# A change to a kernel

A Trainium2 kernel in raw Bass. Each change is traced through the code before it is run; then its result is given, and at the end why.

## The inputs

From the reference program:

~~~python
D_MODEL = 1024
BATCH = 1
SEQ = 128
DEPTH = 2
DEC_BATCH = 1
DEC_SEQ = 512
PAST_LEN = 128
GRID_W = 64
CHUNK = 128
EPS = 1e-6
GMLP_GROUPS = 4
GMLP_W = 256
CONV_W = 256
CONV_K = 31
RET_HEADS = 4
RET_DK = 64
RET_DV = 64
RET_W = RET_HEADS * RET_DV
MLA_HEADS = 4
MLA_Q_LORA = 192
MLA_KV_LORA = 128
MLA_NOPE = 64
MLA_ROPE = 32
MLA_V = 64
MLA_W = MLA_HEADS * MLA_V
MIX_W = GMLP_W + CONV_W + RET_W + MLA_W
ROPE_THETA = 10000.0
N_EXPERTS = 16
EXPERT_FF = 1024
EC_CAPACITY = 2
IN_SIZES = (GMLP_W, GMLP_W, CONV_W, CONV_W, RET_HEADS * RET_DK, RET_HEADS * RET_DK, RET_W, RET_W, RET_W, MLA_Q_LORA, MLA_KV_LORA, MLA_ROPE)
IN_W = sum(IN_SIZES)
F32 = jnp.float32
kernel_name = 'hybrid_prefix_diffusion_trunk'
~~~

The reference program's inputs, by name, type and shape:

~~~text
x_prompt: float32 [1, 128, 1024]
x_sample: float32 [1, 512, 1024]
cache_mla_ckv: float32 [1, 2, 128, 128]
cache_mla_kpe: float32 [1, 2, 128, 32]
state_ret: float32 [1, 2, 2, 4, 64, 64]
c: float32 [1, 1024]
c_ctx: float32 [1024]
w_mod: float32 [2, 1024, 6144]
b_mod: float32 [2, 6144]
norm1_g: float32 [2, 1024]
w_in: float32 [2, 1024, 2656]
sg_norm_g: float32 [2, 256]
sg_w: float32 [2, 4, 128, 128]
sg_b: float32 [2, 4, 128]
conv_w: float32 [2, 31, 256]
conv_b: float32 [2, 256]
conv_ln_g: float32 [2, 256]
conv_ln_b: float32 [2, 256]
conv_pw: float32 [2, 256, 256]
ret_decay_f: float32 [2, 4]
ret_decay_b: float32 [2, 4]
ret_gn_g: float32 [2, 256]
q_norm_g: float32 [2, 192]
w_uq: float32 [2, 192, 384]
kv_norm_g: float32 [2, 128]
w_ukv: float32 [2, 128, 512]
w_out: float32 [2, 1024, 1024]
norm2_g: float32 [2, 1024]
router: float32 [2, 1024, 16]
w_gate: float32 [2, 16, 1024, 1024]
w_up: float32 [2, 16, 1024, 1024]
w_down: float32 [2, 16, 1024, 1024]
final_norm_g: float32 [1024]
~~~

## The kernel

This version passes the check below. Parts that the changes do not touch are left out, as marked.

~~~python
from contextlib import ExitStack
import concourse.bass as bass
from concourse import mybir
import numpy as np
F32 = mybir.dt.float32
U32 = mybir.dt.uint32
ALU = mybir.AluOpType
ACT = mybir.ActivationFunctionType
AX = mybir.AxisListType
P = 128
D = 1024
KD = D // P
DEPTH = 2
TS, TP = 4, 1
NT = TS + TP
CTX = TS
NTOK = NT * P
NKEY = NTOK + P
SAMPLE, PROMPT = TS * P, TP * P
HEADS = 4
GW = 256
# ... lines 22 to 25 left out
CVAL = CROW - 2 * PAD
CPROMPT = SAMPLE + 2 * PAD
QL, KL, ROPE, NOPE, QK = 192, 128, 32, 64, 96
MLA_IN = QL + KL + ROPE
EXPERTS, FF = 16, 1024
KF = FF // P
CAPS, CAPP = 64, 16
HALFW = 512
QW = 256
STRIP = 32
SLOTS = CAPS + STRIP
GROWS = CAPS + CAPP
# ... lines 38 to 46 left out
NSTREAM = 3
# ... lines 48 to 170 left out
LAST = EXPERTS - 1
# ... lines 172 to 181 left out
def spans(sizes):
    out, at = {}, 0
# ... lines 184 to 192 left out
START = 1
class Jobs:
    def __init__(self, jobs, moe, per_expert, done, out, ahead=0):
        self.at = {j: i for i, j in enumerate(jobs)}
# ... lines 197 to 207 left out
    def claim(self, pe, l, job, e=0):
        pe.wait_ge(self.out_sem[self.buf(job)], START + self.half(l, job, e))
    def finish(self, ins):
        ins.then_inc(self.done_sem, 1)
    def wait(self, eng, l, job, e=0):
        eng.wait_ge(self.done_sem, START + self.full(l, job, e) + 1)
    def take(self, ins, job):
        ins.then_inc(self.out_sem[self.buf(job)], 1)
    def taken(self, eng, l, job, e=0):
        eng.wait_ge(self.out_sem[self.buf(job)], START + self.half(l, job, e) + 1)
    def layers_taken(self, eng, l):
        for s in self.out_sem:
            eng.wait_ge(s, START + l * (self.layer // 2) + self.ahead // 2)
    def layers_done(self, eng, l):
        eng.wait_ge(self.done_sem, START + l * self.layer + self.ahead)
    def start(self, eng):
        for s in (self.done_sem, *self.out_sem):
            eng.sem_inc(s, START)
class Chain:
    def __init__(self, eng, sem, per_layer):
        self.eng, self.sem, self.per_layer = eng, sem, per_layer
        self.base, self.n = 0, 0
    def start_layer(self, l, before=0):
# ... lines 231 to 243 left out
def build(nc, io):
    ctx = ExitStack()
    with ctx:
        def sb(name, n):
            return ctx.enter_context(nc.sbuf_tensor(name, [P, n], F32))[:, :]
        def sem(name):
            return ctx.enter_context(nc.semaphore(name))
        def carve(region, at, *dims, parts=(0, P)):
            n = int(np.prod(dims))
            v = region[parts[0]:parts[1], at:at + n]
            names = " ".join(f"d{i}" for i in range(len(dims)))
            return v.rearrange(f"p ({names}) -> p {names}", **{f"d{i}": d for i, d in enumerate(dims)}) if len(dims) > 1 else v
# ... lines 256 to 261 left out
        h_r = sb("ht", KD * NTOK)
# ... lines 263 to 272 left out
        def con(name, *dims, parts=(0, P)):
            return carve(con_r, CAT[name][0], *(dims or (CONSTS[name],)), parts=parts)
        ident, mean_w = con("ident"), con("mean")
# ... lines 276 to 315 left out
        qhT = carve(ring_r, LAT0, HEADS, NTOK, parts=(0, QK))
# ... lines 317 to 351 left out
        g1b = carve(h_r, 0, 2, D)
        qTd = carve(h_r, 2 * D, 2, NG, SAMPLE)
        otmp = carve(h_r, 2 * D, 2, HALFW)
        sret = carve(h_r, 2 * D + 2 * NG * SAMPLE, TS, 2, NG, NOPE)
# ... lines 356 to 362 left out
        moe_at = [0]
        def moe(*dims, parts=(0, P)):
            at = moe_at[0]
            moe_at[0] += int(np.prod(dims))
            assert moe_at[0] <= KD * NTOK
            return carve(h_r, at, *dims, parts=parts)
        g2l, g2q = moe(HALFW), moe(QW)
        ye, yep = moe(HALFW), moe(QW)
        xT = moe(KD, SLOTS)
        HIDDEN0 = moe_at[0]
# ... lines 373 to 385 stand in the diff
        token_no = xn_r[:, CTX * D:CTX * D + SAMPLE]
        last_lat = xn_r[:, CTX * D + SAMPLE:CTX * D + 2 * SAMPLE]
        rows_h = nc.dram_tensor("moe_rows", (NTOK, D), F32, kind="Internal").ap()
        sums_h = nc.dram_tensor("moe_sums", (NTOK + DUMMY, D), F32, kind="Internal").ap()
        psW = ctx.enter_context(nc.psum_tensor("wide", [P, 2, 1024], F32))[:, :, :]
        psT = ctx.enter_context(nc.psum_tensor("turned", [P, 2, 512], F32))[:, :, :]
        psN = ctx.enter_context(nc.psum_tensor("narrow", [P, 2, 512], F32))[:, :, :]
        W = Jobs(W_JOBS, 0, 0, sem("wide_done"), [sem("wide_out0"), sem("wide_out1")])
        T = Jobs(T_JOBS, T_MOE, T_EXPERT, sem("turned_done"), [sem("turned_out0"), sem("turned_out1")])
        N = Jobs(N_JOBS, 0, 0, sem("narrow_done"), [sem("narrow_out0"), sem("narrow_out1")])
        s_consts, s_cond = sem("consts_landed"), sem("cond_landed")
        s_x = [sem(f"x_landed{t}") for t in range(NT)]
# ... lines 398 to 403 stand in the diff
        s_slot = [sem(f"slot_landed{i}") for i in range(RING)]
        s_gu_used, s_dn_used = sem("gateup_used"), sem("down_used")
        s_cond_ready, s_passed = sem("cond_ready"), sem("waits_passed")
        s_dve = sem("vector_step")
        s_mixed = sem("spatial_out")
        s_unit_sq, s_ss, s_rstd, s_xn_act = sem("unit_squares"), sem("squares_added"), sem("rstd_ready"), sem("xn_by_scalar")
# ... lines 410 to 433 left out
        s_silu, s_hm, s_ye, s_yep = sem("silu_ready"), sem("hidden_ready"), sem("latent_rows_out"), sem("context_rows_out")
# ... lines 435 to 437 left out
        def bank(R, job, rows=P):
            return {id(W): psW, id(T): psT, id(N): psN}[id(R)][0:rows, R.buf(job), :]
# ... lines 440 to 443 left out
        def value_parts(j):
            if j == LAST_VALUES:
                dst, n = yT[:, 3 * NG:4 * NG, SAMPLE:NTOK], NG
            else:
                c, t = divmod(j, TS)
                dst, n = yT[:, 3 * NG + c:3 * NG + c + 1, t * P:(t + 1) * P], 1
            o = bank(N, f"pv.{j}")
            return dst, *(o[:, i * n * P:(i + 1) * n * P].rearrange("p (c n) -> p c n", c=n) for i in range(2))
        def sum_job(t, c):
            return COMBINED + 2 * TURNED_TILES.index(t) + c
        def context_part(c, i):
            return bank(T, sum_job(CTX, c))[:, 0:QW] if i == 0 else psW[:, 0, c * HALFW:c * HALFW + QW]
# ... lines 456 to 464 left out
        def _(sp):
            for R, _jobs in RINGS:
                R.start(sp)
            for s in (s_silu, s_hm, s_ye, s_yep):
                sp.sem_inc(s, START)
# ... lines 470 to 472 left out
            for t in range(NT):
                src = io["x_prompt"][0] if t == CTX else io["x_sample"][0, t * P:(t + 1) * P]
                sp.dma_start(x[:, t, :], src).then_inc(s_x[t], 16)
            sp.wait_ge(s_consts, 16)
            def load_head(l, u):
                slot = u - NSTREAM
                sp.wait_ge(s_gu_used, l * EXPERTS * KD + 2 * (slot // 2) + 2)
                settle(sp)
                sp.dma_start(ring[:, slot], mod_part(l, u)).then_inc(s_head[slot], 16)
# ... lines 482 to 489 left out
            def load_unit(l, n):
# ... lines 491 to 498 left out
                if kind == "mod":
                    dst = stream[:, n % NSTREAM].rearrange("p k n -> p (k n)").rearrange("p (k n) -> p k n", k=2)
                    sp.dma_start(dst, mod_part(l, which)).then_inc(s_unit[n % NSTREAM], 16)
# ... lines 502 to 504 left out
                src = {"in": in_h, "out": out_h}[kind][bass.ds(l, 1), :, :, lo:lo + w]
                sp.dma_start(stream[:, n % NSTREAM, :, 0:w], src.rearrange("l p k n -> (l p) k n")).then_inc(s_unit[n % NSTREAM], 16)
            def load_params(l):
                sp.dma_start(par_r[:, NGAIN:], io["params"][bass.ds(l, 1), :, NGAIN:].rearrange("l p n -> (l p) n")).then_inc(s_params, 16)
            def load_gains(l):
                sp.dma_start(par_r[:, 0:NGAIN], io["params"][bass.ds(l, 1), :, 0:NGAIN].rearrange("l p n -> (l p) n")).then_inc(s_gains, 16)
            def load_slot(l, e, slot):
                weights, pair = (io[("w_gate", "w_up")[slot % 2]], slot // 2) if slot < KD else (io["w_down"], slot - KD)
                src = weights[bass.ds(l, 1), bass.ds(e, 1), 2 * P * pair:2 * P * (pair + 1), :]
                sp.dma_start(ring[:, slot].rearrange("p r n -> p (r n)"), src.rearrange("l e (p r) n -> (l e p) (r n)", r=2)).then_inc(s_slot[slot], 16)
            def load_second(l, e, j):
                src = io["w_down"][bass.ds(l, 1), bass.ds(e, 1), 2 * P * j:2 * P * (j + 1), :]
                sp.dma_start(second[:, j].rearrange("p r n -> p (r n)"), src.rearrange("l e (p r) n -> (l e p) (r n)", r=2)).then_inc(s_second[j], 16)
# ... lines 518 to 530 left out
            def layer(l, more):
                for n in range(NSTREAM + 2, NUNIT):
                    load_unit(l, n)
                    if n == UNITS.index(("out", NSTREAM - 1)):
                        T.wait(sp, l, f"ro.{CTX}.1")
                        settle(sp)
                        src = out_h[bass.ds(l, 1), :, :, NSTREAM * GW:(NSTREAM + 1) * GW]
                        sp.dma_start(out3, src.rearrange("l p k n -> (l p) k n")).then_inc(s_out3, 16)
# ... lines 539 to 580 left out
                sp.wait_ge(s_dn_used, (l * EXPERTS + LAST) * 4)
                sp.wait_ge(s_added, 16 * LAST * l + 16 * LAST)
                settle(sp)
                for t in range(NT):
                    if t == CTX:
                        sp.wait_ge(s_ctx_added, 16 * LAST * l + 16 * LAST)
# ... lines 587 to 610 left out
            for t in range(NT):
                sp.wait_ge(s_y[t], 1)
                dst = io["y_prompt"][0] if t == CTX else io["y_sample"][0, t * P:(t + 1) * P]
                sp.dma_start(dst, xn[:, t, :]).then_inc(s_ystored, 16)
            sp.wait_ge(s_ystored, NT * 16)
        @block.tensor
        def _(pe):
# ... lines 618 to 736 left out
            def latents(l):
# ... lines 738 to 744 left out
                rows = [ctxt[:, t, :] for t in range(TS)] + [cache, ctxt[:, CTX, :]]
# ... lines 746 to 911 left out
            def retention(l):
# ... lines 913 to 915 left out
                for t in range(NT):
# ... lines 917 to 919 left out
                    for d in dirs:
                        for c in range(NG):
                            for half in range(2):
                                h = 2 * c + half
                                at = (d * NG + c) * 64
# ... lines 925 to 997 left out
            def tile_logits(l, i):
# ... lines 999 to 1006 left out
                at = t * EXPERTS if s_ else 0
# ... lines 1008 to 1044 left out
            def pick_prompt_rows(l):
# ... lines 1046 to 1048 left out
                for k in range(KD):
                    ins = mm(bank(T, "sel.x")[:, k * CAPP:(k + 1) * CAPP], rows_[:, k // 2, k % 2, :], prompt_sel, start=True, stop=True)
                T.finish(ins)
            def first_context_gate_up(l):
# ... lines 1053 to 1057 left out
                for k in range(KD):
# ... lines 1059 to 1061 left out
                    for w in range(2):
                        for q in range(4):
                            ins = mm(o[q * STRIP:(q + 1) * STRIP, w * QW:(w + 1) * QW], xT[:, k, CAPS:SLOTS],
                                     gate_up(k, w)[:, q * QW:(q + 1) * QW], start=(k == 0 and w == 0), stop=(k == KD - 1 and w == 1))
                W.finish(ins)
            def turn_first_context_hidden(l):
# ... lines 1068 to 1070 left out
                for j in range(QW // P):
                    ins = nc.tensor.transpose(bank(T, "ht0")[:, j * P:(j + 1) * P], hmp[:, j * P:(j + 1) * P], ident)
                T.finish(ins)
            def first_context_down(l):
                T.taken(pe, l, "ht0")
                N.claim(pe, l, "dn0")
                for k in range(KF):
                    if k % 2 == 0:
                        pe.wait_ge(s_slot[KD + k // 2], (DOWN_FIRST * l + 1) * 16)
                    q_, j = divmod(k, QW // P)
                    for q in range(4):
                        ins = mm(bank(N, "dn0")[q * STRIP:(q + 1) * STRIP, 0:QW], hmpT[:, j, q_ * STRIP:(q_ + 1) * STRIP], ring[:, KD + k // 2, k % 2, q * QW:(q + 1) * QW],
                                 start=(k == 0), stop=(k == KF - 1))
                N.finish(ins)
            def router_bias(l):
# ... lines 1086 to 1093 left out
                for s_ in range(2):
                    ins = mm(bank(N, "bias")[:, s_ * EXPERTS:(s_ + 1) * EXPERTS], ident[0:2, s_:s_ + 1].broadcast_to([2, P]), bias_rows[0:2, :], start=True, stop=True)
                N.finish(ins)
            def choose(l, which):
# ... lines 1098 to 1102 left out
                o = bank(T, "afft.s", 2 * STRIP)
                transposes(l, "afft.s", [(o[:, n * P:(n + 1) * P], aff[:, 2 * n:2 * n + 2, :].rearrange("p a e -> p (a e)")) for n in range(2)])
            def turn_tables(l):
                pe.wait_ge(s_chosen, l + 1)
                T.claim(pe, l, "tables")
                settle(pe)
                o = bank(T, "tables")
# ... lines 1110 to 1116 stand in the diff
                W.claim(pe, l, "g2.s")
                o = bank(W, "g2.s")
                for k in range(KD):
                    ins = nc.tensor.transpose(o[:, k * P:(k + 1) * P], modT[:, 5 * KD + k, 1:2].broadcast_to([P, P]), ident)
                W.finish(ins)
            def prompt_g2(l):
                W.claim(pe, l, "g2.p")
                o = bank(W, "g2.p")
                for j in range(QW // P):
                    for q in range(4):
                        col = modT[:, 5 * KD + q * (QW // P) + j, 0:1].broadcast_to([P, STRIP])
                        ins = mm(o[q * STRIP:(q + 1) * STRIP, j * P:(j + 1) * P], col, ident, start=True, stop=True)
                W.finish(ins)
            def turn_rows_in(l, e, ahead):
                pe.wait_ge(s_rows, (l * EXPERTS + e + ahead) * 16 + 16)
                for i in range(T_EXPERT):
# ... lines 1133 to 1136 left out
                    for k in range(4):
                        ins = nc.tensor.transpose(bank(T, job)[:, k * GROWS:(k + 1) * GROWS], rows[:, (4 * i + k) * P:(4 * i + k + 1) * P], ident[0:GROWS, 0:GROWS])
# ... lines 1139 to 1141 left out
            def latent_gate_up(m, first=False):
                for k in range(KD):
# ... lines 1144 to 1146 left out
                    for w in range(2):
                        for h in range(2):
                            ins = mm(psW[h * 64:(h + 1) * 64, 0, w * HALFW:(w + 1) * HALFW], xT[:, k, 0:CAPS], gate_up(k, w)[:, h * HALFW:(h + 1) * HALFW], start=(k == 0), stop=(k == KD - 1))
# ... lines 1150 to 1153 left out
            def context_gate_up(l, m, first_of_loop=False, turn=False):
                if not first_of_loop:
                    pe.wait_ge(s_hT, hidden_no(l, m - 1, 1))
                for k in range(KD):
                    for w in range(2):
                        for q in range(4):
                            ins = mm(psW[q * STRIP:(q + 1) * STRIP, 1, w * QW:(w + 1) * QW], xT[:, k, CAPS:SLOTS],
                                     gate_up(k, w)[:, q * QW:(q + 1) * QW], start=(k == 0 and w == 0), stop=(k == KD - 1 and w == 1))
# ... lines 1162 to 1167 stand in the diff
                for j in range(n):
                    ins = nc.tensor.transpose(dst[:, j * P:(j + 1) * P], src[:, j * P:(j + 1) * P], ident)
                ins.then_inc(s_turned, 1)
            def down_first(count):
                return lambda k: ring[:, KD + k // 2, k % 2, :], s_slot[KD:RING], count
            def down_second(count):
                return lambda k: second[:, k // 2, k % 2, :], s_second, count
            def latent_down(l, m, down, first=False, turn=False):
                pe.wait_ge(s_hT, hidden_no(l, m, 0, first))
                pe.wait_ge(s_ye, START + m)
                weights, landed, count = down
                for k in range(KF):
                    if k % 2 == 0:
                        pe.wait_ge(landed[k // 2], count * 16)
                    h_, j = divmod(k, HALFW // P)
                    for c in range(2):
                        ins = mm(psN[c * 64:(c + 1) * 64, 0, :], hmT[:, j, h_ * 64:(h_ + 1) * 64], weights(k)[:, c * HALFW:(c + 1) * HALFW], start=(k == 0), stop=(k == KF - 1))
# ... lines 1185 to 1187 left out
                        continue
                    if k == KF - 1:
                        ins.then_inc(s_lat_down, 1)
                    if turn and k == TURN_AFTER:
                        turn_hidden(l, m, 1)
            def context_down(l, m, down, blocks=range(KF)):
                pe.wait_ge(s_hT, hidden_no(l, m, 1))
                pe.wait_ge(s_yep, START + m)
                weights = down[0]
                for k in blocks:
                    q_, j = divmod(k, QW // P)
                    for q in range(4):
                        ins = mm(psW[q * STRIP:(q + 1) * STRIP, 1, HALFW:HALFW + QW], hmpT[:, j, q_ * STRIP:(q_ + 1) * STRIP], weights(k)[:, q * QW:(q + 1) * QW],
# ... lines 1201 to 1206 stand in the diff
                    T.taken(pe, l, i)
                latent_gate_up(m, True)
                turn_rows_in(l, 0, 1)
                turn_hidden(l, m, 0, True)
                N.taken(pe, l, "dn0")
                latent_down(l, m, down_first(DOWN_FIRST * l + 1), first=True)
            def expert(l, e, down, earlier):
                m = l * EXPERTS + e
                for i in range(T_EXPERT):
                    T.taken(pe, l, i, e)
                latent_gate_up(m)
                context_gate_up(l, m, first_of_loop=earlier is None)
                if earlier:
                    context_down(l, m - 1, earlier)
# ... lines 1221 to 1226 stand in the diff
                for i in range(T_EXPERT):
                    T.taken(pe, l, i, LAST)
                latent_gate_up(m)
                context_down(l, m - 1, earlier)
                context_gate_up(l, m, turn=True)
                latent_down(l, m, down, turn=True)
                context_down(l, m, down, range(KF // 2))
                pe.wait_ge(s_ye, START + m + 1)
# ... lines 1235 to 1238 left out
                pe.wait_ge(s_yep, START + m + 1)
                combine_context(l)
            def combine_latent(l, tiles):
                for t in tiles:
                    for c in range(2):
# ... lines 1244 to 1251 left out
                        mm(psW[:, 0, c * HALFW:(c + 1) * HALFW], sel, ye[p, :], start=True, stop=True).then_inc(s_odd_summed, 1)
            def combine_context(l):
# ... lines 1254 to 1256 left out
                for i in range(2):
                    for c in range(2):
                        q = 2 * c + i
                        p = slice(q * STRIP, (q + 1) * STRIP)
                        ins = mm(context_part(c, i), last_con[p, :], yep[p, :], start=True, stop=True)
# ... lines 1262 to 1265 left out
            for l in range(DEPTH):
                unit_no[0] = 0
                pe.wait_ge(s_ye, START + EXPERTS * l)
                for s in STEPS:
                    kind, _, arg = s.partition(":")
                    if kind == "norm1":
                        pe.wait_ge(s_yep, START + EXPERTS * l)
# ... lines 1273 to 1359 left out
        def _(act):
# ... lines 1361 to 1364 left out
            def norm_std(n):
                act.wait_ge(s_ss, n + 1)
                A(std, ss, ACT.Sqrt, scale=1.0 / D, bias=con("eps")).then_inc(s_std, 1)
# ... lines 1368 to 1423 left out
            def decays(l):
                A(lgt[:, 0, :], par("dec"), ACT.Exp, scale=float(np.log(2.0))).then_inc(s_dexp, 1)
# ... lines 1426 to 1458 left out
            def scales_out(l, j):
                dst, _, scales_ = value_parts(j)
                N.wait(act, l, f"pv.{j}")
                A(dst, scales_, ACT.Identity).then_inc(s_scales_out, 1)
# ... lines 1463 to 1473 left out
            for l in range(DEPTH):
                for s in STEPS:
# ... lines 1476 to 1485 left out
                    elif kind == "in":
# ... lines 1487 to 1499 left out
                        elif arg in ("u", "rq", "rk"):
                            dst = dict(u=uT, rq=qT, rk=kT)[arg]
# ... lines 1502 to 1507 left out
                        elif arg == "vg":
                            rows_out(l, "vg", vg)
                            act.wait_ge(s_vss, l + 1)
                            A(vstd, vss, ACT.Sqrt, scale=1.0 / GW, bias=con("eps")).then_inc(s_vstd, 1)
# ... lines 1512 to 1515 left out
                        if arg == "mla":
                            act.wait_ge(s_mss, l + 1)
                            A(mstd[:, 0, :], mss[:, 0, :], ACT.Sqrt, scale=1.0 / QL, bias=con("eps"))
                            A(mstd[:, 1, :], mss[:, 1, :], ACT.Sqrt, scale=1.0 / KL, bias=con("eps")).then_inc(s_mstd, 1)
                    elif kind == "latents":
                        act.wait_ge(s_lat, l + 1)
                        act.dma_start(io["new_ckv"][0, bass.ds(l, 1)].rearrange("l p n -> (l p) n"), ctxt[:, CTX, 0:KL]).then_inc(s_ctx_out, 16)
                        act.dma_start(io["new_kpe"][0, bass.ds(l, 1)].rearrange("l p n -> (l p) n"), ctxt[:, CTX, KL:KL + ROPE]).then_inc(s_ctx_out, 16)
# ... lines 1524 to 1530 left out
                        for i, (lo, hi) in enumerate(((0, 512), (512, NKEY))):
                            src = bank(T, f"kpe.{i}")[NOPE:QK, 0:hi - lo].unsqueeze(1).broadcast_to([ROPE, HEADS, hi - lo])
                            out(T, l, f"kpe.{i}", khT[NOPE:QK, :, lo:hi], src)
                    elif kind == "mla_q":
                        for j, n in enumerate((2, 2, 1)):
                            src = bank(W, f"q.{j}").rearrange("p (t n) -> p t n", t=2)[:, 0:n, 0:HEADS * QK]
# ... lines 1537 to 1570 left out
                    elif kind == "retention":
# ... lines 1572 to 1576 left out
                        for d in range(2):
                            dst = io["new_state"][0, bass.ds(l, 1), d].rearrange("l (c f) k e -> (l f k) c e", f=2)
                            act.dma_start(dst, kvs[:, CTX, d].rearrange("p (c e) -> p c e", c=NG)).then_inc(s_st_out, 16)
                        def ret_std(t):
                            act.wait_ge(s_ovar, l * NT + t + 1)
                            A(rdev[:, t, :], rvar[:, t, :], ACT.Sqrt, scale=1.0 / NOPE, bias=con("eps")).then_inc(s_ostd, 1)
# ... lines 1583 to 1603 left out
                    elif kind == "out":
# ... lines 1605 to 1616 left out
                        def routing(tiles, n):
                            act.wait_ge(s_ss2, n + 1)
                            A(std[:, tiles], ss[:, tiles], ACT.Sqrt, scale=1.0 / D, bias=con("eps")).then_inc(s_std2, 1)
# ... lines 1620 to 1640 left out
                    elif kind == "gu0":
                        W.wait(act, l, "gu0")
                        A(in_chunks(hmp), paired(bank(W, "gu0")[:, 0:QW]), ACT.Silu).then_inc(s_silu, 1)
# ... lines 1644 to 1662 left out
                def silu(m, part, first=False):
                    if part == 0:
# ... lines 1665 to 1668 left out
                        A(in_chunks(hm), paired(psW[:, 0, 0:HALFW]), ACT.Silu).then_inc(s_silu, 1)
                    else:
                        act.wait_ge(s_gu_used, (m + 2) * KD)
                        A(in_chunks(hmp), paired(psW[:, 1, 0:QW]), ACT.Silu).then_inc(s_silu, 1)
                def hidden_out(m, part, first=False):
                    act.wait_ge(s_turned, hidden_no(l, m, part, first))
                    if part == 0:
                        A(hmT.rearrange("p j c -> p (j c)"), psW[:, 0, 0:HALFW], ACT.Identity).then_inc(s_hT, 1)
                    else:
                        A(hmpT.rearrange("p j c -> p (j c)"), psW[:, 1, 0:QW], ACT.Identity).then_inc(s_hT, 1)
# ... lines 1679 to 1698 left out
            for t in range(NT):
# ... lines 1700 to 1702 left out
                A(std[:, t:t + 1], ss_unit[:, t, 0:1], ACT.Sqrt, scale=1.0 / D, bias=con("eps")).then_inc(s_last_std, 1)
# ... lines 1704 to 1707 left out
        def _(dve):
# ... lines 1709 to 1722 left out
            def modulation(l, lo, hi):
                for which, u in mod_steps(lo, hi):
# ... lines 1725 to 1735 left out
                    dst, src = mod_rows[:, g % 2, :], bank(N, job)[:, 0:GW]
# ... lines 1737 to 1742 left out
            def scales(l, dst, sc, gain):
                V.scalar_tensor_tensor(dst, sc, 1.0, gain.unsqueeze(2).broadcast_to([P, KD, 2]), ALU.add, ALU.mult).then_inc(s_scale, 1)
# ... lines 1745 to 1759 left out
            def decays(l):
                dve.wait_ge(s_dexp, l + 1)
                y, u, d, z, ln, lg = (lgt[:, i, :] for i in range(6))
                V.tensor_scalar(u, y, -1.0, 1.0, ALU.mult, ALU.add).then_inc(s_dec, 1)
# ... lines 1764 to 1773 left out
                V.tensor_scalar(kd[:, HEADS:2 * HEADS], lg[:, HEADS:2 * HEADS], con("kpos")[:, 1:2], None, ALU.mult).then_inc(s_lg, 1)
            def latents(l):
# ... lines 1776 to 1779 left out
                V.tensor_reduce(mss[:, 1, :], lat_sq[:, :, QL:QL + KL], AX.X, ALU.add).then_inc(s_mss, 1)
# ... lines 1781 to 1794 left out
                V.tensor_tensor(ctxt[:, :, 0:KL], ctxt[:, :, 0:KL], par("kvg").unsqueeze(1).broadcast_to([P, NT, KL]), ALU.mult).then_inc(s_lat, 1)
            def rotate_queries(l):
# ... lines 1797 to 1799 left out
                shape = [P, TS, HEADS, ROPE // 4]
# ... lines 1801 to 1806 left out
                V.tensor_tensor(q, q, rot_q, ALU.add).then_inc(s_qrot, 1)
# ... lines 1808 to 1813 left out
            def taps(l):
# ... lines 1815 to 1817 left out
                for k in range(TAPS):
                    for c in range(NG):
                        src = glu[:, c, k:k + CVAL]
# ... lines 1821 to 1829 left out
            def spatial_norm(l):
# ... lines 1831 to 1835 left out
                V.tensor_reduce(vss, sq, AX.X, ALU.add).then_inc(s_vss, 1)
                dve.wait_ge(s_vstd, l + 1)
                link(V.reciprocal(vrstd, vstd))
                V.tensor_tensor(vg, vg, vrstd.unsqueeze(2).broadcast_to([P, NT, GW]), ALU.mult).then_inc(s_vn, 1)
# ... lines 1840 to 1849 left out
            def mix_out(l):
# ... lines 1851 to 1853 left out
                for c in range(NG):
                    job = f"mix.{c}"
                    W.wait(dve, l, job)
                    src = bank(W, job)[:, 0:NTOK].rearrange("p (t n) -> p t n", t=NT)
                    dst = yT[:, c, :].rearrange("p (t n) -> p t n", t=NT)
# ... lines 1859 to 1862 left out
            def score_max(l, i):
# ... lines 1864 to 1867 left out
                src = o[:, 0:HEADS * P].rearrange("p (h n) -> p h n", h=HEADS) if h == "ctx" else o[:, 0:NTOK]
# ... lines 1869 to 1878 left out
            def values_out(l, j):
                job = f"pv.{j}"
                N.wait(dve, l, job)
                dst, o, _ = value_parts(j)
# ... lines 1883 to 1924 left out
            def centre(l, t):
# ... lines 1926 to 1928 left out
                V.scalar_tensor_tensor(heads(t), rsums[:, t, :].unsqueeze(2).broadcast_to([P, 8, NOPE]), 1.0 / NOPE, heads(t), ALU.mult, ALU.add).then_inc(s_ocen, 1)
# ... lines 1930 to 1933 left out
            def ret_finish(l, t):
# ... lines 1935 to 1945 left out
                V.tensor_tensor(yct[:, t, :].rearrange("p (c f e) -> p f c e", c=NG, f=2), o[:, :, 0], o[:, :, 1], ALU.add).then_inc(s_yc, 1)
# ... lines 1947 to 1966 left out
            def residual(l, i, half):
# ... lines 1968 to 1983 left out
                V.tensor_tensor(x[:, t, c], x[:, t, c], otmp[:, half], ALU.add).then_inc(s_res, 1)
# ... lines 1985 to 1992 left out
            def route_weights(l):
                rt = par("router", KD, EXPERTS)[:, :, 0:EXPERTS]
                dve.wait_ge(s_scale, 3 * l + 2)
                for s_ in range(2):
                    ins = V.tensor_tensor(routed[:, s_], rt, A2[:, :, s_:s_ + 1].broadcast_to([P, KD, EXPERTS]), ALU.mult)
                ins.then_inc(s_routed, 1)
            def affinity(l, which):
                tiles, sides, job, last = ((slice(CTX, NT), [CTX], "lg.p", 0), (slice(0, TS), range(TS), "lg.s", NT - 1))[which]
                n, width = 2 * l + which, len(sides)
                if which == 0:
                    V.memset(aff[:, :, EXPERTS:STRIP], 0.0)
                dve.wait_ge(s_unit_sq, 2 * (l * NT + last) + 2)
                V.tensor_reduce(ss[:, tiles], ss_unit[:, tiles, 0:2], AX.X, ALU.add).then_inc(s_ss2, 1)
# ... lines 2006 to 2010 left out
                for k, t in enumerate(sides):
                    ins = V.scalar_tensor_tensor(aff[:, AFF_AT[t], 0:EXPERTS], bank(N, job)[:, k * EXPERTS:(k + 1) * EXPERTS], rstd[:, t:t + 1], bias[:, which, :], ALU.mult, ALU.add)
# ... lines 2013 to 2015 left out
                def each(v):
                    return v[:, tiles].unsqueeze(2).broadcast_to([P, width, EXPERTS])
# ... lines 2018 to 2020 left out
                link(V.tensor_reduce(asum[:, tiles], a, AX.X, ALU.add))
                link(V.reciprocal(arec[:, tiles], asum[:, tiles]))
                V.tensor_tensor(a, a, each(arec), ALU.mult).then_inc(s_aff, 1)
            def merge_halves():
                V.tensor_copy(picks[:, 0], found[0:EXPERTS, 0:CAPS])
                V.tensor_copy(other[:, 0, ::-1], found[STRIP:STRIP + EXPERTS, 0:CAPS])
                link(V.tensor_copy(other[:, 1, ::-1], values[STRIP:STRIP + EXPERTS, 0:CAPS]))
                V.tensor_tensor(picks[:, 1], values[0:EXPERTS, 0:CAPS], other[:, 1], ALU.is_ge)
                link(V.scalar_tensor_tensor(picks[:, 0], picks[:, 0], -float(HALF_TOK), other[:, 0], ALU.add, ALU.subtract))
                link(V.tensor_tensor(picks[:, 0], picks[:, 0], picks[:, 1], ALU.mult))
                V.scalar_tensor_tensor(picks[:, 0], picks[:, 0], float(HALF_TOK), other[:, 0], ALU.add, ALU.add)
                link(V.tensor_tensor(picks[:, 1], values[0:EXPERTS, 0:CAPS], other[:, 1], ALU.max))
            def choose(l, which):
                for job, lo, hi, at, cap, n in ((("afft.s", 0, HALF_TOK, 0, CAPS, 2 * STRIP), ("afft.p", HALF_TOK, HALF_TOK + PROMPT, CAPS, CAPP, EXPERTS))[which],):
                    w = work[0:n, lo:hi]
# ... lines 2036 to 2038 left out
                    for r in range(cap // 8):
                        c = slice(at + 8 * r, at + 8 * r + 8)
# ... lines 2041 to 2043 left out
                        V.max_index(found[0:n, c], values[0:n, c], w)
                        link(V.match_replace(w, values[0:n, c], w, -1.0))
                if which:
                    V.tensor_copy(prompt_row[0:2, :], found[0:2, CAPS:GROWS]).then_inc(s_prompt_row, 1)
                    return
                dve.wait_ge(s_zeros, l + 1)
                V.tensor_copy(spread[:, CAPS:GROWS], found[0:EXPERTS, CAPS:GROWS])
                merge_halves()
                V.tensor_copy(spread[:, 0:CAPS], picks[:, 0])
                for j, (sample, src) in enumerate(((picks[:, 0], found[0:EXPERTS]), (picks[:, 1], values[0:EXPERTS]))):
# ... lines 2054 to 2069 stand in the diff
            def prompt_slots(l):
                T.wait(dve, l, "sel.x")
                dst, shape = xT[:, :, CAPS:GROWS], [P, KD, CAPP]
                T.take(V.tensor_tensor(dst, bank(T, "sel.x")[:, 0:KD * CAPP].rearrange("p (k s) -> p k s", k=KD), A2p[:, :, 0:1].broadcast_to(shape), ALU.mult), "sel.x")
                T.taken(dve, l, "sel.x")
                V.tensor_tensor(dst, dst, shift2p[:, :, 0:1].broadcast_to(shape), ALU.add).then_inc(s_prompt_x, 1)
            def first_context_hidden(l):
                dve.wait_ge(s_silu, START + 2 * l * EXPERTS + 1)
                W.take(V.tensor_tensor(in_chunks(hmp), in_chunks(hmp), paired(bank(W, "gu0")[:, QW:2 * QW]), ALU.mult), "gu0")
# ... lines 2079 to 2085 stand in the diff
            def hidden(m, i, first=False):
                h, up = ((hm, psW[:, 0, HALFW:2 * HALFW]), (hmp, psW[:, 1, QW:2 * QW]))[i]
                dve.wait_ge(s_silu, START + 2 * m + i + 1 + first)
                V.tensor_tensor(in_chunks(h), in_chunks(h), paired(up), ALU.mult).then_inc(s_hm, 1)
            def gathered(l, e, ahead):
                job = ahead * T_EXPERT + 1
                T.wait(dve, l, job, e)
                for k in range(4):
                    for s_, lo, n in ((1, 0, CAPS), (0, CAPS, CAPP))[:1 + ahead]:
                        ins = V.tensor_scalar(xT[:, 4 + k, lo:lo + n], bank(T, job)[:, k * GROWS + lo:k * GROWS + lo + n],
                                              A2p[:, 4 + k, s_:s_ + 1], shift2p[:, 4 + k, s_:s_ + 1], ALU.mult, ALU.add)
                T.take(ins, job)
            def rows_out(l, e, first=False):
                m = l * EXPERTS + e
                if first:
                    dve.wait_ge(s_dn_used, 4 * m + 4)
                else:
                    dve.wait_ge(s_lat_down, m - l)
                if l or not first:
                    dve.wait_ge(s_added, 16 * (LAST * l + e))
                V.scalar_tensor_tensor(ye, psN[:, 0, :], slot_gates[:, 0, bass.ds(e, 1)], g2l, ALU.mult, ALU.mult).then_inc(s_ye, 1)
# ... lines 2107 to 2114 stand in the diff
                hidden(m, 1)
# ... lines 2116 to 2126 stand in the diff
                V.tensor_scalar(last_con, token_no[:, 0:PROMPT], last_places[:, 1:2], None, ALU.is_equal).then_inc(s_last, 1)
                rows_out(l, LAST)
                context_rows_out(l, LAST)
            def combined(l, t):
                dve.wait_ge(s_x[t], 16 * l + 32)
                if t not in TURNED_TILES:
                    dve.wait_ge(s_odd_summed, 4 * l + t + 1)
                    V.tensor_tensor(x[:, t, :], x[:, t, :], psW[:, 0, :], ALU.add).then_inc(s_odd_added, 1)
                    dve.wait_ge(s_odd_added, 2 * l + (t + 1) // 2)
                    return
                if t < TS:
                    T.wait(dve, l, sum_job(t, 1))
                    xs = x[:, t, :].rearrange("p (c n) -> p c n", c=2)
                    V.tensor_tensor(xs, xs, psT, ALU.add).then_inc(s_even_added, 1)
# ... lines 2141 to 2144 left out
                for c in range(2):
                    job = sum_job(t, c)
                    xs = x[:, t, c * HALFW:(c + 1) * HALFW]
                    T.wait(dve, l, job)
                    for i in range(2):
                        part = xs[:, i * QW:(i + 1) * QW]
                        ins = V.tensor_tensor(part, part, context_part(c, i), ALU.add)
# ... lines 2152 to 2260 left out
        def _(pool):
            Q = nc.gpsimd
            with pool.Fori(0, DEPTH) as l:
                W.wait(pool, l, "mla_a.s")
                settle(pool)
                for c in range(NG):
                    for lo, n in ((0, PAD), (PAD + SAMPLE, 2 * PAD), (CROW - PAD, PAD)):
                        ins = Q.memset(glu[:, c, lo:lo + n], 0.0)
# ... lines 2269 to 2271 left out
                for d in range(2):
                    Q.tensor_tensor(qTd[:, d].rearrange("p c (t n) -> p c t n", t=TS), qT[:, :, 0:SAMPLE].rearrange("p c (t n) -> p c t n", t=TS),
                                    qdec[:, d].unsqueeze(2).broadcast_to([P, NG, TS, P]), ALU.mult).then_inc(s_qtd, 1)
# ... lines 2275 to 2278 left out
                for d in range(2):
                    Q.tensor_tensor(kdk[:, d].rearrange("p t (h n) -> p t h n", h=HEADS), ktok.rearrange("p t (h n) -> p t h n", h=HEADS),
                                    kd[:, d * HEADS:(d + 1) * HEADS].unsqueeze(1).unsqueeze(3).broadcast_to([P, NT, HEADS, NOPE]), ALU.mult).then_inc(s_kdk, 1)
                for j in ("rgf.s", "rgf.p", "rgb.s", "rgb.p"):
                    W.taken(pool, l, j)
                for t in range(POOL_TILES):
                    pool.wait_ge(s_oscaled, l * POOL_TILES + t + 1)
                    o = otok[:, t, :].rearrange("p (f d c e) -> p f d c e", f=2, d=2, c=NG)
                    for d in range(2):
                        Q.tensor_tensor(o[:, :, d], o[:, :, d], gates[:, d, t, :].rearrange("p (c f e) -> p f c e", c=NG, f=2), ALU.mult).then_inc(s_gated, 1)
                    pool.wait_ge(s_gated, 2 * POOL_TILES * l + 2 * t + 2)
                    Q.tensor_tensor(yct[:, t, :].rearrange("p (c f e) -> p f c e", c=NG, f=2), o[:, :, 0], o[:, :, 1], ALU.add).then_inc(s_yc, 1)
                N.wait(pool, l, "lg.s")
                settle(pool)
                Q.memset(xT[:, :, GROWS:SLOTS], 0.0)
                Q.memset(spread[:, GROWS:GROWS + 4 * P], 0.0).then_inc(s_zeros, 1)
# ... lines 2295 to 2301 stand in the diff
                settle(pool)
                gather(0)
                Q.iota(token_no, [[1, SAMPLE]], base=0, channel_multiplier=0, allow_small_or_imprecise_dtypes=True).then_inc(s_token_no, 1)
# ... lines 2305 to 2313 stand in the diff
                for e in range(LAST):
                    if e + 2 < EXPERTS:
# ... lines 2316 to 2323 stand in the diff
                add_context(LAST - 1)
_OUT_SHAPES = (("y_prompt", (1, PROMPT, D)), ("y_sample", (1, SAMPLE, D)), ("new_ckv", (1, DEPTH, P, KL)),
               ("new_kpe", (1, DEPTH, P, ROPE)), ("new_state", (1, DEPTH, 2, HEADS, NOPE, NOPE)))
_BIG = ("x_prompt", "x_sample", "w_mod", "w_in", "w_out", "w_gate", "w_up", "w_down")
def _constants():
    c = np.zeros((P, NCONST), np.float32)
    def put(name, v):
        lo, hi = CAT[name]
        c[:, lo:hi] = np.asarray(v, np.float32).reshape(-1, hi - lo)
    j, i = np.arange(P)[:, None], np.arange(P)[None, :]
    put("ident", np.eye(P))
    put("mean", np.full((P, P), 1.0 / GW))
    put("expo", np.concatenate([np.maximum(i - j, 0), np.maximum(j - i, 0)], 1))
    put("mask", np.concatenate([i >= j, j >= i], 1) * float(NOPE) ** -0.5)
    put("qpos", np.concatenate([np.tile(i + 1, (P, 1)), np.tile(P - i, (P, 1))], 1))
    put("kpos", np.concatenate([P - 1 - j, j], 1))
    tok = np.arange(SAMPLE)
    inv = (np.float32(10000.0) ** (-np.arange(0, ROPE // 2, 2, dtype=np.float32) / np.float32(ROPE // 2))).astype(np.float32)
    ra, ca = ((v.astype(np.float32)[:, None] * inv) for v in (tok // 64, tok % 64))
    ang = np.concatenate([ra, ra, ca, ca], 1).reshape(TS, P, ROPE).transpose(1, 0, 2)
    sign = np.repeat(np.array([-1.0, 1.0, -1.0, 1.0], np.float32), ROPE // 4)
    put("cos", np.cos(ang))
# ... lines 2346 to 2352 stand in the diff
def _params(a):
    out = np.zeros((DEPTH, P, NPARAM), np.float32)
    def put(name, v, rows=slice(0, P), cols=None):
        lo, hi = PAT[name]
        lo, hi = (lo, hi) if cols is None else (lo + cols[0], lo + cols[1])
        out[:, rows, lo:hi] = v.reshape(DEPTH, -1, hi - lo)
    def columns(v):
        return v.reshape(DEPTH, -1, P).transpose(0, 2, 1)
    def everywhere(v):
        return np.repeat(v.reshape(DEPTH, 1, -1), P, axis=1)
    def paired_columns(v):
        return v.reshape(DEPTH, -1, P, 2).transpose(0, 2, 1, 3)
    put("n2p", paired_columns(a["norm2_g"]))
    put("bmodp", paired_columns(a["b_mod"][:, 3 * D:5 * D]))
    for name, key in (("n1g", "norm1_g"), ("n2g", "norm2_g"), ("bmod", "b_mod"), ("sgg", "sg_norm_g"), ("convb", "conv_b"),
                      ("lng", "conv_ln_g"), ("lnb", "conv_ln_b"), ("gng", "ret_gn_g")):
        put(name, columns(a[key]))
    rt = np.zeros((DEPTH, P, KD, EXPERTS), np.float32)
    rt[..., 0:EXPERTS] = a["router"].reshape(DEPTH, KD, P, EXPERTS).transpose(0, 2, 1, 3)
    put("router", rt)
    df, db = a["ret_decay_f"], a["ret_decay_b"]
    put("dec", everywhere(df), cols=(0, 4))
    put("dec", everywhere(db), cols=(4, 8))
    for half in range(2):
        rows = slice(64 * half, 64 * half + 64)
        put("dec", everywhere(df[:, half::2])[:, :64], rows, (8, 10))
        put("dec", everywhere(db[:, half::2])[:, :64], rows, (10, 12))
        put("sgb", everywhere(a["sg_b"][:, half::2])[:, :64], rows)
    put("convw", a["conv_w"].reshape(DEPTH, TAPS, NG, P).transpose(0, 3, 2, 1))
    put("sgw", a["sg_w"].transpose(0, 3, 1, 2))
    put("pw", a["conv_pw"].reshape(DEPTH, NG, P, GW).transpose(0, 2, 1, 3))
    put("qg", everywhere(a["q_norm_g"]))
    put("kvg", everywhere(a["kv_norm_g"]))
    put("wuq", a["w_uq"][:, 0:P], cols=(0, HEADS * QK))
    put("wuq", a["w_uq"][:, P:QL], slice(0, QL - P), (HEADS * QK, 2 * HEADS * QK))
    put("wukv", a["w_ukv"])
    put("cache", a["cache_mla_ckv"][0], cols=(0, KL))
    put("cache", a["cache_mla_kpe"][0], cols=(KL, KL + ROPE))
    put("s0", a["state_ret"][0].reshape(DEPTH, 2, NG, P, NOPE).transpose(0, 3, 1, 2, 4))
    return out
def kernel(**inputs):
    import concourse.bacc as bacc
    from concourse.bass_utils import run_bass_kernel_spmd
    a = {k: np.ascontiguousarray(v) for k, v in inputs.items()}
    arrays = {k: a[k] for k in _BIG}
    cond = np.zeros((P, KD, STRIP), np.float32)
    cond[:, :, 0:2] = np.stack([a["c_ctx"], a["c"][0]]).reshape(2, KD, P).transpose(2, 1, 0)
    arrays["cond"] = cond.reshape(P, KD * STRIP)
# ... lines 2401 to 2403 left out
    io = {k: nc.dram_tensor(k, v.shape, F32, kind="ExternalInput").ap() for k, v in arrays.items()}
    for name, shape in _OUT_SHAPES:
        io[name] = nc.dram_tensor(name, shape, F32, kind="ExternalOutput").ap()
# ... lines 2407 to 2409 left out
~~~

## The check

Each version is built for the chip and then run in the instruction-level simulator with its race detector on. The run must end, and the outputs must be finite and agree with the reference within bounds. A version can fail by a data race, a semaphore race, a deadlock, NaN or inf, wrong values, a read of memory that it has not written, or a refusal by the build. The simulator fills memory that was never written with NaN and refuses most reads of bytes that still belong to an earlier tile.

## Change 1, to the kernel above

~~~diff
--- before.py
+++ after.py
@@ -373,13 +373,15 @@
         hm, hmp = moe(HALFW), moe(QW)
         HIDDENT0 = moe_at[0]
         hmT, hmpT = moe(HALFW // P, P), moe(QW // P, P)
-        spread = carve(h_r, HIDDENT0, GROWS + 4 * P, parts=(0, EXPERTS))
+        spread = carve(h_r, HIDDENT0, GROWS + 4 * P + 4 * CAPP, parts=(0, EXPERTS))
         tables = moe(3 * EXPERTS).bitcast(U32).rearrange("p (a e) -> p a e", a=3)
         slot_gates = moe(2, EXPERTS)
         values = moe(GROWS, parts=(0, 2 * STRIP))
         found = moe(GROWS, parts=(0, 2 * STRIP)).bitcast(U32)
         aff = moe(NT, STRIP)
         work = moe(HALF_TOK + PROMPT, parts=(0, 2 * STRIP))
+        dense_yep = work[:, 0:QW]
+        real_slots = carve(h_r, moe_at[0] - PROMPT, 4 * CAPP)
         picks, other = (moe(2, CAPS, parts=(0, EXPERTS)) for _ in range(2))
         rows = xn_r[0:GROWS, 3 * D:4 * D]
         last_places, last_con = moe(2), moe(PROMPT)
@@ -398,6 +400,7 @@
         s_head = [sem(f"head_unit_landed{u}") for u in range(NSTREAM, MOD_FIRST)]
         s_x_kept, s_rows_kept = sem("x_stored"), sem("rows_stored")
         s_rows, s_added, s_ctx_added = sem("expert_rows_landed"), sem("latent_rows_added"), sem("context_rows_added")
+        s_squeezed, s_dense_yep = sem("context_rows_squeezed"), sem("squeezed_rows_out")
         s_second = [sem(f"second_down_landed{j}") for j in range(4)]
         s_params, s_gains, s_mod = sem("params_landed"), sem("gains_landed"), sem("mod_units_done")
         s_unit = [sem(f"unit_landed{i}") for i in range(NSTREAM)]
@@ -1110,7 +1113,8 @@
                 eye = ident[0:EXPERTS, 0:EXPERTS]
                 nc.tensor.transpose(o[0:GROWS, 0:EXPERTS], spread[:, 0:GROWS], eye)
                 for j in range(4):
-                    ins = nc.tensor.transpose(o[:, (j + 1) * EXPERTS:(j + 2) * EXPERTS], spread[:, GROWS + j * P:GROWS + (j + 1) * P], eye)
+                    nc.tensor.transpose(o[:, (j + 1) * EXPERTS:(j + 2) * EXPERTS], spread[:, GROWS + j * P:GROWS + (j + 1) * P], eye)
+                ins = nc.tensor.transpose(o[0:4 * CAPP, 5 * EXPERTS:6 * EXPERTS], spread[:, GROWS + 4 * P:], eye)
                 T.finish(ins)
             def sample_g2(l):
                 N.taken(pe, l, "modc.5")
@@ -1162,6 +1166,7 @@
                     ins.then_inc(s_gu_used, 1)
                     if turn and k == TURN_AFTER:
                         turn_hidden(l, m, 0)
+                        squeeze(l, LAST - 1)
             def turn_hidden(l, m, part, first=False):
                 src, dst, n = ((hm, psW[:, 0, 0:HALFW], HALFW // P), (hmp, psW[:, 1, 0:QW], QW // P))[part]
                 pe.wait_ge(s_hm, START + hidden_no(l, m, part, first))
@@ -1201,6 +1206,11 @@
                                  start=(k == 0), stop=(k == KF - 1))
                     if k % 2:
                         ins.then_inc(s_dn_used, 1)
+            def squeeze(l, e):
+                pe.wait_ge(s_yep, START + l * EXPERTS + e + 1)
+                if l or not isinstance(e, int) or e:
+                    pe.wait_ge(s_dense_yep, LAST * l + e)
+                mm(psW[0:4 * CAPP, 1, HALFW + QW:HALFW + 2 * QW], real_slots, yep, start=True, stop=True).then_inc(s_squeezed, 1)
             def first_expert(l):
                 m = l * EXPERTS
                 for i in range(T_EXPERT):
@@ -1221,6 +1231,7 @@
                 turn_hidden(l, m, 0)
                 turn_rows_in(l, e, 1)
                 turn_hidden(l, m, 1)
+                squeeze(l, e - 1)
                 latent_down(l, m, down)
             def last_expert(l, down, earlier):
                 m = l * EXPERTS + LAST
@@ -2054,16 +2065,18 @@
                     lat, con_ = (spread[:, GROWS + (2 * j + i) * P:GROWS + (2 * j + i + 1) * P] for i in range(2))
                     V.tensor_copy(lat.rearrange("e (c s) -> e c s", c=2), sample.unsqueeze(1).broadcast_to([EXPERTS, 2, CAPS]))
                     ins = V.tensor_copy(con_.rearrange("e (q s) -> e q s", q=4)[:, :, 0:CAPP], src[:, CAPS:GROWS].unsqueeze(1).broadcast_to([EXPERTS, 4, CAPP]))
+                ins = V.tensor_copy(spread[:, GROWS + 4 * P:].rearrange("e (q s) -> e q s", q=4), found[0:EXPERTS, CAPS:GROWS].unsqueeze(1).broadcast_to([EXPERTS, 4, CAPP]))
                 ins.then_inc(s_chosen, 1)
             def make_tables(l):
                 T.wait(dve, l, "tables")
                 o = bank(T, "tables")
                 V.tensor_scalar(tables[0:GROWS, 0], o[0:GROWS, 0:EXPERTS], con("rows")[0:GROWS, 0:1], None, ALU.add)
-                for j, step in ((1, 2.0), (2, 4.0)):
-                    V.tensor_scalar(tables[:, j], o[:, j * EXPERTS:(j + 1) * EXPERTS], step, con("rows")[:, j:j + 1], ALU.mult, ALU.add)
+                for j, step, at, n in ((1, 2.0, 1, P), (2, 4.0, 5, 4 * CAPP)):
+                    V.tensor_scalar(tables[0:n, j], o[0:n, at * EXPERTS:(at + 1) * EXPERTS], step, con("rows")[0:n, j:j + 1], ALU.mult, ALU.add)
                 V.tensor_copy(last_places, o[:, EXPERTS:3 * EXPERTS].rearrange("p (a e) -> p a e", a=2)[:, :, LAST])
                 T.take(V.tensor_copy(slot_gates, o[:, 3 * EXPERTS:5 * EXPERTS].rearrange("p (a e) -> p a e", a=2)), "tables")
                 T.taken(dve, l, "tables")
+                V.tensor_copy(real_slots.rearrange("p (q s) -> p q s", q=4), ident.rearrange("p (q s) -> p q s", s=STRIP)[:, :, 0:CAPP])
             def prompt_mask(l):
                 T.wait(dve, l, "sel.b")
                 T.take(V.tensor_scalar(prompt_sel, bank(T, "sel.b")[:, 0:CAPP], con("kpos")[:, 1:2], rstd[:, CTX:CTX + 1], ALU.is_equal, ALU.mult), "sel.b")
@@ -2079,7 +2092,7 @@
             def first_context_rows(l):
                 N.wait(dve, l, "dn0")
                 if l:
-                    dve.wait_ge(s_ctx_added, 16 * LAST * l)
+                    dve.wait_ge(s_squeezed, LAST * l)
                 V.scalar_tensor_tensor(yep, bank(N, "dn0")[:, 0:QW], slot_gates[:, 1, 0:1], g2q, ALU.mult, ALU.mult).then_inc(s_yep, 1)
                 dve.wait_ge(s_yep, START + l * EXPERTS + 1)
                 dve.sem_inc(N.out_sem[N.buf("dn0")], 1)
@@ -2107,8 +2120,13 @@
             def context_rows_out(l, e):
                 m = l * EXPERTS + e
                 dve.wait_ge(s_dn_used, 4 * m + 4)
-                dve.wait_ge(s_ctx_added, 16 * (LAST * l + e))
+                dve.wait_ge(s_squeezed, LAST * l + e)
                 V.scalar_tensor_tensor(yep, psW[:, 1, HALFW:HALFW + QW], slot_gates[:, 1, bass.ds(e, 1)], g2q, ALU.mult, ALU.mult).then_inc(s_yep, 1)
+            def squeezed_out(l, e):
+                dve.wait_ge(s_squeezed, LAST * l + e + 1)
+                if l or not isinstance(e, int) or e:
+                    dve.wait_ge(s_ctx_added, 16 * (LAST * l + e))
+                V.tensor_copy(dense_yep, psW[0:4 * CAPP, 1, HALFW + QW:HALFW + 2 * QW]).then_inc(s_dense_yep, 1)
             def expert(l, e, earlier=True):
                 m = l * EXPERTS + e
                 hidden(m, 0)
@@ -2116,11 +2134,13 @@
                 if earlier:
                     context_rows_out(l, e - 1)
                 gathered(l, e, 1)
+                squeezed_out(l, e - 1)
                 rows_out(l, e)
             def last_expert(l):
                 m = l * EXPERTS + LAST
                 hidden(m, 0)
                 context_rows_out(l, LAST - 1)
+                squeezed_out(l, LAST - 1)
                 hidden(m, 1)
                 dve.wait_ge(s_token_no, l + 1)
                 V.tensor_scalar(last_lat, token_no, last_places[:, 0:1], None, ALU.is_equal)
@@ -2295,7 +2315,7 @@
                 def gather(e):
                     Q.indirect_dma_start(rows, None, rows_h, bass.IndirectOffsetOnAxis(tables[0:GROWS, 0, e:e + 1], 0)).then_inc(s_rows, 16)
                 def add(dst, src, j, e, added):
-                    Q.indirect_dma_start(dst, bass.IndirectOffsetOnAxis(tables[:, j, e:e + 1], 0), src, None, compute_op=ALU.add).then_inc(added, 16)
+                    Q.indirect_dma_start(dst, bass.IndirectOffsetOnAxis(tables[0:src.shape[0], j, e:e + 1], 0), src, None, compute_op=ALU.add).then_inc(added, 16)
                 halves, quarters = (sums_h.rearrange("t (a n) -> (t a) n", n=w) for w in (HALFW, QW))
                 pool.wait_ge(s_rows_kept, 16 * NT * l + 16 * NT)
                 T.taken(pool, l, "tables")
@@ -2305,9 +2325,9 @@
                 pool.wait_ge(s_x_kept, NT * 16 * l + NT * 16)
                 settle(pool)
                 def add_context(e):
-                    pool.wait_ge(s_yep, START + l * EXPERTS + e + 1)
+                    pool.wait_ge(s_dense_yep, LAST * l + e + 1)
                     settle(pool)
-                    add(quarters, yep, 2, e, s_ctx_added)
+                    add(quarters, dense_yep, 2, e, s_ctx_added)
                 T.wait(pool, l, 1)
                 settle(pool)
                 gather(1)
@@ -2316,8 +2336,8 @@
                         T.wait(pool, l, T_EXPERT * (e + 1) + 1)
                         settle(pool)
                         gather(e + 2)
-                    if e != 1:
-                        add_context(max(e - 1, 0))
+                    if e:
+                        add_context(e - 1)
                     pool.wait_ge(s_ye, START + l * EXPERTS + e + 1)
                     settle(pool)
                     add(halves, ye, 1, e, s_added)
@@ -2346,7 +2366,7 @@
     put("sin", np.sin(ang) * sign)
     p = np.arange(P)
     q, slot = p // STRIP, p % STRIP
-    put("rows", np.stack([SAMPLE * (p >= CAPS), p // CAPS, q + 4 * np.where(slot < CAPP, SAMPLE, NTOK + slot - CAPP)], 1))
+    put("rows", np.stack([SAMPLE * (p >= CAPS), p // CAPS, p // CAPP + 4 * SAMPLE], 1))
     put("strips", np.stack([p == STRIP * q_ + c_ for q_ in range(PARTS) for c_ in range(2)], 1))
     put("eps", np.full((P, 1), EPS))
     return c
~~~

### Trace

1. Hunks in order.
 - Carves: `spread` grows by 64 columns; `dense_yep = work[:, 0:QW]`; `real_slots` is 64 columns at `moe_at[0] - PROMPT`.
 - New semaphores `s_squeezed`, `s_dense_yep`.
 - `turn_tables`: a sixth transpose into `o[0:64, 80:96]`.
 - `context_gate_up(turn=True)`: calls `squeeze(l, LAST - 1)`.
 - `squeeze`: a matmul into `psW[0:64, 1, 768:1024]`.
 - PE `expert`: `squeeze(l, e - 1)` before `latent_down`.
 - `choose` and `make_tables`: fill the new table, then `real_slots`.
 - `first_context_rows`, `context_rows_out`: wait `s_squeezed` in place of `s_ctx_added`.
 - DVE: `squeezed_out`, called in `expert` and `last_expert`.
 - Pool: `add` slices the table; `add_context` reads `dense_yep`; the loop moves its first context add.
 - Constant `rows`, column 2.

2. Offsets in `h_r`, taking HALF_TOK as 256 (half of SAMPLE; its line is left out). g2l/g2q end at 768, ye/yep at 1536, xT (8*96) at 2304, hm/hmp at 3072, hmT/hmpT at 3840, tables 3888, slot_gates 3920, values 4000, found 4080, aff 4240, work 4624. `spread` is 80+512+64 = 656 columns from 3072, inside the 768 of hmT and hmpT. `dense_yep` is 4240 to 4496 and `real_slots` 4496 to 4560. They do not overlap, and no allocation grows.

3. Are the new bytes written before they are read? The new `spread` columns are wholly written by the `tensor_copy` from `found`, which now carries `s_chosen`; the PE waits on that. Table 2 is written on rows 0 to 63, and `add` reads `tables[0:src.shape[0], ...]` with 64 rows. `real_slots` is a full 128x64 copy of `ident`, made on DVE before any yep; `squeeze` waits `s_yep`, which a later DVE instruction raises. Closed.

4. Values. `real_slots[p, 16q+s]` is 1 where p = 32q+s, so output row 16q+s is yep row 32q+s. The table gives 4*index + p//16 + 2048, the quarter row of prompt token `index`. Row 17 gives q=1, slot 1, as wanted. Padding rows meet zeros in `real_slots` and are finite, since `xT[:, :, GROWS:SLOTS]` is zeroed. Correct.

5. Could the counts deadlock? DVE trip e=1: `squeezed_out(0)` waits `s_squeezed` 1, and for l=0 skips the add wait. PE trip 1 raises it after yep 0. Trip e=8: `squeezed_out(7)` needs `s_ctx_added` 16*7, adds 0 to 6. Pool iteration 7 issues add_context(6) before waiting for ye 7, so rows_out(8) is not needed. Last: `squeezed_out(14)` needs adds 0 to 13; iteration 14 issues 13, and add_context(14) closes at 15 adds. Layer 1 starts at 15 on each count. No cycle.

6. Does the first yep after the change still protect later uses of `h_r`? Formerly yep 15 waited for 15 adds; now it waits only for 15 squeezes. The DMA of add 14 may still read `dense_yep` then. The next layer's normalised rows reuse that region. SP waits `s_ctx_added` for 15 adds before it loads the context tile, and `combined` waits on `s_x[CTX]`. `norm_std` takes `A(std, ss, ACT.Sqrt, ...)` over all tiles at once, so the normalised rows come after the context tile. On the printed lines this is ordered.

7. Accumulation. `psW` is [P, 2, 1024] fp32, two banks per buffer. Buffer 1 columns 512 to 1023 are one bank. `context_down` accumulates in columns 512:768 of it and `squeeze` writes 768:1024 with `start=True`. The Trainium skill's PSUM page says a first matmul clears the bits of the whole bank in the quadrants written. Does a squeeze fall inside an open context_down? In `expert`, context_down(e-1) finishes all eight k before squeeze(e-1); in `last_expert`, the squeeze falls in `context_gate_up`, which accumulates in the other bank. No sum is lost.

8. The same bank across engines. Squeeze(e-1) writes after `s_yep`, so DVE has finished reading columns 512:768. `squeezed_out(e-1)` then reads `psW[0:4 * CAPP, 1, HALFW + QW:...]`. What keeps the next PE write to this bank, context_down(e) in trip e+1, behind that read?

 PE after squeeze(e-1), with e=2: latent_down(2); trip 3: `T.taken(pe, l, i, e)`, latent_gate_up, context_gate_up, context_down(2). DVE trip 2 order: ..., context_rows_out(1), gathered(2,1), squeezed_out(1), rows_out(2).
 - `T.taken` for expert 3 is met by `gathered(l, 2, 1)`, which precedes squeezed_out(1).
 - `context_gate_up` waits `s_hT` for hidden part 1 of expert 2. PE turns that before squeeze(1), and ACT copies it; squeezed_out(1) cannot precede.
 - `context_down` waits the same `s_hT` and `pe.wait_ge(s_yep, START + m)` with m=2, met by yep 1, again before squeezed_out(1).
 - `s_dense_yep` is awaited only in `squeeze`; the wait for squeezed_out(1) stands in squeeze(2), after context_down(2).
 - `s_ye` for rows_out(2) is awaited in latent_down(3), also after context_down(2), as is turn_hidden(3,0), whose `s_hm` would imply rows_out(2).

9. Does another engine carry the order? `squeezed_out` raises only `s_dense_yep`, which Pool reads in add_context(1), iteration 2. Gather(3), for the rows PE needs, was issued in iteration 1, before it. The printed part of the weight loads shows no DVE semaphore. Lines 1144 to 1146 in `latent_gate_up` are left out; the printed calls give them no DVE count.

10. Is it a conflict when the columns differ? The skill's PSUM page says engines must be kept apart by bank and quadrant, not by address, and that a TensorE write with a VectorE read at disjoint columns collides. Here both touch quadrants 0 and 1 of one bank. In `squeezed_out` DVE may additionally be held by `s_ctx_added`, a DMA completion that PE does not await. In practice latent_down and two gate-up passes lie between, so the overlap needs a late add, but no wait excludes it. In `last_expert`, context_down(14) faces squeezed_out(13) the same way; context_down(15) is safe, since turn_hidden part 1 waits for hidden(m,1), after squeezed_out(14).

11. Weighing: layout, values, counts and the reuse across layers close. The remaining fault is context_down(e) against squeezed_out(e-1) in one PSUM bank, unordered from trip 2 to 3 onward. The forecast is a reported race over that bank; the doubt is whether a left-out wait orders it or whether the detector compares bytes only.

Verdict before the run: it fails with a data race (chance of passing: 36 in 100).

### Result

The version failed with a data race.

~~~text
PsumBankConflict: PSUM bank conflict (core 0): PE WRITE(wide) and the earlier DVE READ(wide) both use PSUM bank 3, partitions 0-31, and nothing orders them: the earlier instruction is DVE instruction #409 and engine PE is only synchronized with DVE instructions through #408.
Prior Instruction I-8899 : DVE TensorCopy wait:S[context_rows_squeezed]>=1 out=[dt.float32@ht_set+4240:[[5120, 64], [1, 256]]] in=[dt.float32@wide_set+1792:[[2048, 64], [1, 256]]]  update:S[squeezed_rows_out]++1
Current Instruction I-3239 :  PE Matmult wait:S[context_rows_out]>=R[PE_tmp_3236] out=[dt.float32@wide_set+1536:[[2048, 32], [1, 256]]] in=[dt.float32@ring_set+16384:[[24576, 128], [1, 256]], dt.float32@ht_set+3584:[[5120, 128], [1, 32]]] start_tensor_calc=True stop_tensor_calc=False tile_size=(128, 32) tile_position=(0, 0) 
~~~

## Trying a fix

Step 8 found this: DVE #409, `squeezed_out`, reads bank 3 at `wide_set+1792` while the PE's `context_down` writes `wide_set+1536`, synchronized only through #408. `context_down` must await expert m-1's `s_dense_yep`: `LAST * l` plus the expert number, or `m - l`. Inside `context_down` it serves every caller.

~~~diff
--- before.py
+++ after.py
@@ -1199,4 +1199,5 @@
                 pe.wait_ge(s_hT, hidden_no(l, m, 1))
                 pe.wait_ge(s_yep, START + m)
+                pe.wait_ge(s_dense_yep, m - l)
                 weights = down[0]
                 for k in blocks:
~~~

Before `context_down` of expert j the PE now awaits squeezed_out(j-1), which needs squeeze(j-1) from the trip before and context adds through j-2. Pool issues the last of those in iteration j-1, so no cycle appears. In `last_expert` the final count is `LAST * l + 15`, raised before `hidden(m, 1)`. The remaining risk is a second fault that the first one hid, around the reused `h_r` region or in left-out lines. Chance of passing: 80 in 100.

The patched version passed the check.

The run confirms that the new wait orders the reported pair, and the check finds no second fault behind it; the patched version was not run on a chip. One detail before the run is wrong for expert 15: `squeeze(l, LAST - 1)` stands in the same trip as its `context_down`, earlier in it, and not in the trip before. No cycle follows from that. The patch cures the fault and keeps the change whole. It gives up the overlap of `context_down` with a copy that a late context add holds back. From expert 1 on, the same count awaited in `squeeze` is now already met.

## Why change 1 failed

The rule that decides goes by bank and quadrant, not by address; the Trainium skill's PSUM page has it. The page measured collisions at disjoint columns, with wrong reads and status 1004, so a run on a chip can go wrong when the two overlap in time (not run). During the experts the kernel before the change had one DVE reader of this region, `context_rows_out`, and its own `s_yep` held `context_down` back.

The trace in hindsight. Step 8 decided it, by listing the waits before `context_down` and finding each met before `squeezed_out`; step 10 supplied the bank rule.

One number in step 11 is false: "unordered from trip 2 to 3 onward". `squeezed_out(0)` is in DVE trip 1 and `context_down` of expert 1 in PE trip 2, and nothing orders these either; the message's count of 1 shows that copy. For it, with l=0, the add wait that step 10 mentions is skipped.

One phrase in step 8 is also false: "squeezed_out(1) cannot precede". The copy may come before ACT's `s_hT`, since nothing orders the two; what holds is that `s_hT` does not require it.

The result settles both doubts of step 11: no left-out wait ordered the pair, and the detector compares banks, not bytes. Step 9 rested partly on left-out lines, step 2 on an assumed HALF_TOK. The pair `context_down(14)` and `squeezed_out(13)` in step 10 is covered by the patched version's wait too.

To carry over. When a change adds a second reader to a PSUM bank, list every later TensorE write to that bank and quadrant, whatever its columns, and check that its waits, directly or through other ordered work, put it after the new read and not only after the old one.
